# A change to a kernel

A Trainium2 kernel in raw Bass. Each change is traced through the code before it is run; then its result is given, and at the end why.

## The inputs

From the reference program:

~~~python
D_MODEL = 1024
BATCH = 1
SEQ = 512
DEPTH = 2
N_EVEN = (DEPTH + 1) // 2
N_ODD = DEPTH // 2
A_HEADS = 8
HEAD_DIM = 64
A_WIDTH = A_HEADS * HEAD_DIM
ATTN_BLOCK = 128
B_WIDTH = D_MODEL // 2
B_BLOCKS = 8
B_BLOCK_DIM = B_WIDTH // B_BLOCKS
CONV_WIDTH = 4
RG_C = 8.0
IN_AB = 3 * A_WIDTH + A_HEADS + 2 * B_WIDTH
C_WIDTH = 2 * D_MODEL
C_GROUPS = 8
C_GROUP_DIM = C_WIDTH // C_GROUPS
C_CHUNK = 128
MEM_LEN = 256
X_HEADS = 4
X_HEAD_DIM = D_MODEL // X_HEADS
N_GROUPS = 4
EXPERTS_PER_GROUP = 8
N_EXPERTS = N_GROUPS * EXPERTS_PER_GROUP
TOP_K = 2
D_EXPERT = D_MODEL // 2
EPS = 1e-6
kernel_name = "hybrid_fox_rglru_gmlp_hmoe"
~~~

The reference program's inputs, by name, type and shape:

~~~text
x: float32 [1, 512, 1024]
mem: float32 [1, 256, 1024]
norm_mix: float32 [2, 1024]
norm_cross: float32 [2, 1024]
norm_mem: float32 [2, 1024]
norm_ffn: float32 [2, 1024]
ab_w_in: float32 [1, 1024, 2568]
ab_f_bias: float32 [1, 8]
ab_q_gain: float32 [1, 64]
ab_k_gain: float32 [1, 64]
ab_conv_w: float32 [1, 4, 512]
ab_conv_b: float32 [1, 512]
ab_wa: float32 [1, 8, 64, 64]
ab_ba: float32 [1, 512]
ab_wx: float32 [1, 8, 64, 64]
ab_bx: float32 [1, 512]
ab_lambda: float32 [1, 512]
ab_w_out: float32 [1, 1024, 1024]
c_w_in: float32 [1, 1024, 4096]
c_b_in: float32 [1, 4096]
c_v_gain: float32 [1, 2048]
c_w_s: float32 [1, 8, 128, 128]
c_b_s: float32 [1, 8, 128]
c_w_out: float32 [1, 2048, 1024]
x_wq: float32 [2, 1024, 1024]
x_wkv: float32 [2, 1024, 2048]
x_wo: float32 [2, 1024, 1024]
x_q_gain: float32 [2, 256]
x_k_gain: float32 [2, 256]
moe_wg: float32 [2, 1024, 4]
moe_bg: float32 [2, 4]
moe_we: float32 [2, 1024, 32]
moe_be: float32 [2, 32]
moe_w_gate: float32 [2, 32, 1024, 512]
moe_w_up: float32 [2, 32, 1024, 512]
moe_w_down: float32 [2, 32, 512, 1024]
~~~

## The kernel

This version passes the check below. Parts that the changes do not touch are left out, as marked.

~~~python
from contextlib import ExitStack
import concourse.bass as bass
from concourse import mybir
F32 = mybir.dt.float32
F32R = mybir.dt.float32r
U32 = mybir.dt.uint32
I32 = mybir.dt.int32
ACT = mybir.ActivationFunctionType
ALU = mybir.AluOpType
AX = mybir.AxisListType
P = 128
D = 1024
KD = D // P
T = 512
TM = T // P
MEM = 256
MM = MEM // P
LAYERS = 2
# ... lines 19 to 29 left out
C_GROUPS, C_DIM = 8, 256
GROUPS, PER_GROUP = 4, 8
EXPERTS = GROUPS * PER_GROUP
FE = 512
KF = FE // P
SLOTS = 64
# ... lines 36 to 38 left out
PAIRS = EXPERTS // 2
BATCHES = PAIRS // 2
STAGES = 6
OVER = 26
# ... lines 43 to 55 stand in the diff
THIN = (KD - 1) * 2 * ROUTES + ROUTES + P
STEPS = 4
def dense_plan():
    plan, unit = {}, 0
    for layer in range(LAYERS):
        dense = ([("in", 10), ("out", 4)] if layer % 2 == 0 else [("cin", 16), ("cout", 8)])
        for name, units in dense + [("kv", 6), ("xq", 4), ("kv3", 2), ("xo", 4)]:
            plan[name, layer] = (unit, units)
            unit += units
        plan["moe", layer] = (unit, EXPERTS * 6)
        unit += EXPERTS * 6
    return plan
PLAN = dense_plan()
def filled(b):
    return SLOTS if b < 2 else CAP
def by_expert(ap, n):
    return ap.rearrange("p (e s) -> p e s", s=SLOTS)[:, :, 0:n]
def ring_plan():
    where, nth, last, prev, loads = {}, {}, {}, {}, [0] * (MOE_RING + 1)
    for (name, layer), (u0, n) in PLAN.items():
        if name == "moe":
            for s in range(RING, MOE_RING + 1):
                last.pop(s, None)
        for unit in range(u0, u0 + n):
# ... lines 80 to 86 stand in the diff
    return where, nth, prev
SLOT, NTH_LOAD, USED_BY = ring_plan()
STEP0 = {}
# ... lines 90 to 98 left out
def round_plan():
    names, half = [], {}
    for l in range(LAYERS):
# ... lines 102 to 126 left out
        names += [("route", l, 0), ("logits", l, 0), ("rank", l, 0), ("total", l, 0)]
        half["route", l, 0] = 0
# ... lines 129 to 135 left out
    return {name: i for i, name in enumerate(names)}, half, nth
# ... lines 137 to 149 left out
for _name, _parts, _shape in (("fbias", A_HEADS, (1,)), ("qg", A_DIM, (1,)), ("kg", A_DIM, (1,)),
                              ("convw", P, (4, CONV)), ("convb", P, (4,)), ("bab", P, (4,)), ("bxb", P, (4,)),
                              ("lam", P, (4,)), ("xqg", P, (LAYERS, 2)), ("xkg", P, (LAYERS, 2)),
                              ("gcol", P, (LAYERS, KD)), ("ub", P, (16,)), ("vg", P, (16,)),
                              ("rbias", P, (LAYERS, GROUPS + EXPERTS))):
# ... lines 155 to 159 left out
def program(nc, A, out):
    ctx = ExitStack()
    with ctx:
# ... lines 163 to 169 left out
        def sb(name, shape, dt=F32, over=None, skip=0):
            if over is None:
                off = at[0]
                at[0] += -(-width(shape) // 32) * 32
            else:
                off = spot[over][0] + skip
                assert skip + width(shape) <= spot[over][1], (name, over)
            spot[name] = (off, width(shape))
            return nc.alloc_sbuf_tensor_at(name, shape, dt, offset=off)
# ... lines 179 to 181 left out
        ring = sb("ring", [P, RING, UNIT])
# ... lines 183 to 185 left out
        slot6 = sb("slot6", [P, UNIT], over="split_buf")
        acts = sb("acts", [P, 8192])
        ah = sb("ah", [P, KD, T], F32R, over="acts")
        al = sb("al", [P, KD, T], F32R, over="acts", skip=16384)
        nat = sb("nat", [P, 2, D])
        slot7 = sb("slot7", [P, UNIT], over="nat")
        gain = sb("gain", [P, 2, D])
        slot8 = sb("slot8", [P, UNIT], over="gain")
        ident = sb("ident", [P, P])
        before = sb("before", [P, P], F32R)
# ... lines 196 to 199 left out
        iota = sb("iota", [P, SLOTS])
        ids = sb("ids", [P, EXPERTS])
        fold = sb("fold", [2 * ROUTES, ROUTES])
# ... lines 203 to 208 stand in the diff
        mean, vnorm, rnorm, epsn = (norms[:, j, :, :] for j in range(4))
        gcols = sb("gcols", [P, 3 * LAYERS * KD])
        rx = sb("rx", [P, TM])
        xms = sb("xms", [P, 2, TM])
        xrs = sb("xrs", [P, TM])
        grow = sb("grow", [P, LAYERS, KD])
# ... lines 215 to 218 left out
        slot9 = sb("slot9", [P, UNIT], over="work")
        extra = sb("extra", [P, 16384])
# ... lines 221 to 240 left out
        gstage = sb("gstage", [LAYERS * KD, P], over="work", skip=7168)
        gstage2 = sb("gstage2", [2 * LAYERS * KD, P], over="work", skip=7680)
# ... lines 243 to 245 left out
        E = 1024
# ... lines 247 to 254 left out
        pt0 = sb("pt0", [P, PT_COLS], over="acts", skip=8 * E)
        pt1 = sb("pt1", [P, PT_COLS], over="acts", skip=24 * E)
        pt2 = sb("pt2", [P, PT_COLS], over="nat")
        pt3 = sb("pt3", [P, PT_COLS], over="extra", skip=56 * E)
        negcr = sb("negcr", [P, T], F32R, over="nat", skip=5 * E)
# ... lines 260 to 262 left out
        qn = sb("qn", [P, TM, A_W], over="nat")
# ... lines 264 to 272 left out
        v1 = sb("v1", [P, TM, C_W], over="extra", skip=0)
        uT = sb("uT", [P, 16, T], over="extra", skip=32 * E)
        gh = sb("gh", [P, 16, T], F32R, over="acts")
# ... lines 276 to 282 stand in the diff
        mem = sb("mem", [P, MM, D], over="nat")
        mem_junk = sb("mem_junk", [P, D], over="wblk")
        mh = sb("mh", [P, KD, MEM], F32R, over="extra", skip=0)
# ... lines 286 to 291 left out
        ptX = [sb(f"ptX{h}", [P, MM, T], over="extra", skip=4 * h * E) for h in range(2)]
# ... lines 293 to 307 left out
        emask = sb("emask", [P, TM, EXPERTS], over="extra", skip=23 * E)
        sel = sb("sel", [P, 2, TM, EXPERTS], over="extra", skip=24 * E)
        cnt = sb("cnt", [P, TM, EXPERTS], F32R, over="extra", skip=26 * E)
        rt1 = sb("rt1", [P, TM, EXPERTS], over="extra", skip=27 * E)
        rt2 = sb("rt2", [P, TM, EXPERTS], over="extra", skip=27 * E + 512)
        tab = sb("tab", [P, EXPERTS, TM, 2], over="extra", skip=9 * E)
# ... lines 314 to 317 left out
        xg = sb("xg", [P, 2, KD, 4 * SLOTS], over="extra", skip=12 * E)
        yh = sb("yh", [P, D], F32R, over="acts", skip=0)
        yl = sb("yl", [P, D], F32R, over="acts", skip=4 * E)
        selT = sb("selT", [P, 2, T], F32R, over="acts", skip=8 * E)
        selr = sb("selr", [P, 2, T], over="acts", skip=8 * E)
        rank_src = sb("rank_src", [P, TM, P], over="acts", skip=8 * E)
        weight_src = sb("weight_src", [P, TM, P], over="acts", skip=10 * E)
        scale_src = sb("scale_src", [P, TM, P], over="split_buf", skip=10 * E)
        wtmp = sb("wtmp", [P, T], over="split_buf", skip=10 * E)
        weight_rows = sb("weight_rows", [P, T], over="split_buf", skip=8 * E)
        rank_rows = sb("rank_rows", [P, T], over="extra", skip=30 * E)
        scale_rows = sb("scale_rows", [P, T], over="thin_w")
# ... lines 330 to 341 stand in the diff
        ps = ctx.enter_context(nc.psum_tensor("ps", [P, 8, 512], F32))
        ring_full = [sem(f"ring_full{i}") for i in range(MOE_RING + 1)]
        wh_ready, wl_ready, w_used = sem("wh_ready"), sem("wl_ready"), sem("w_used")
# ... lines 345 to 358 left out
        S = {n: sem(n) for n in (
# ... lines 360 to 363 left out
            "gains_loaded gains_loaded2 gains_turned gains_ready f_scaled k_rounded k_copied gb_scaled u_scaled u_out blocks_loaded mem_loaded spatial_done v_pre v_out vbias_loaded bs_loaded v_scaled ws_loaded ws_masked ws_turned wsT_ready gt_ready gt_hi gt_lo "
            "g_sub g_exp e_sub e_exp cnt_ready tab_ready "
            "small_scaled x_half xt_turned xt_hi xt_lo half_squares x_rstd xn_hi xn_lo xn_low lg_copied oh_tile oh_ready x_gathered xg_ready rows_src rows_turned rows_ready selT_ready wcol_ready silu_done "
            "h_ready hT_done hT_ready yh_ready y_split mixed y_added half_down half_mixed half_out"
        ).split()}
        over_full = [sem(f"over_full{l}") for l in range(LAYERS)]
        over_step = [sem(f"over_step{l}") for l in range(LAYERS)]
# ... lines 371 to 373 left out
        x_in = A["x"].rearrange("b (m p) d -> p (b m) d", p=P)
        x_out = out.rearrange("b (m p) d -> p (b m) d", p=P)
        mem_in = A["mem"].rearrange("b (m p) d -> p (b m) d", p=P)
# ... lines 377 to 379 left out
        def dense_unit(name, l, u):
            if name == "cout":
                c, part = divmod(u, 4)
                return kcols(A["c_w_out"][0], 512 * c, 512)[:, 4 * part:4 * part + 4], 512
            c = u // 2
            w, col = {"in": (A["ab_w_in"][0], IN_COL[c % 5]),
                      "out": (A["ab_w_out"][0], 512 * c),
                      "cin": (A["c_w_in"][0], 512 * ((c + 4) % 8)),
                      "kv": (A["x_wkv"][l], 512 * c),
                      "kv3": (A["x_wkv"][l], 512 * 3),
                      "xq": (A["x_wq"][l], 512 * c),
                      "xo": (A["x_wo"][l], 512 * c)}[name]
# ... lines 392 to 395 left out
        def expert_unit(l, q, j):
            stage, p = divmod(j, 2)
            if stage < 4:
                w = A["moe_w_gate" if stage < 2 else "moe_w_up"]
                src = w[l][bass.ds(q * 2 + p, 1)].rearrange("a (p k) f -> p (a k) f", p=P)
                return src[:, 4 * (stage % 2):4 * (stage % 2) + 4], 512
            src = A["moe_w_down"][l][bass.ds(q * 2 + p, 1)].rearrange("a (p k) f -> p (a k) f", p=P)
            return src[:, 2 * (stage - 4):2 * (stage - 4) + 2], 1024
        def units_before(unit):
            dense = sum(min(max(unit - u, 0), n) for (name, _), (u, n) in PLAN.items() if name != "moe")
# ... lines 406 to 412 stand in the diff
        def by_row(v):
            return v.rearrange("p (c k) -> p k c", k=KD)
        def half_by_row(v, c):
# ... lines 416 to 436 left out
        def wait_taken(eng, name):
            eng.wait_ge(taken[HALF[name]], NTH[name] + 1)
# ... lines 439 to 444 left out
        def gain_of_step(t):
            for (name, l), t0 in STEP0.items():
                if t0 <= t < t0 + STEPS * PLAN[name, l][1]:
                    if name not in GAIN_OF:
                        return None
                    at_ = (KINDS.index(GAIN_OF[name]) * LAYERS + l) * KD + (t - t0) % KD
                    return gcols[:, at_:at_ + 1]
            raise AssertionError(t)
        def split_hi(act, pos, upto):
            for t in range(pos, upto):
                unit, s = unit_of_step(t)
# ... lines 456 to 458 left out
                if s == 0:
                    act.wait_ge(ring_full[SLOT[unit]], 16 * NTH_LOAD[unit])
                after(act, w_used, t - STAGE + 1)
                act.activation(wh[:, t % STAGE, :], ring[:, SLOT[unit], 512 * s:512 * (s + 1)],
                               ACT.Copy, **({} if g is None else dict(scale=g))).then_inc(wh_ready, 1)
            return max(pos, upto)
        def split_lo(dve, pos, upto):
            for t in range(pos, upto):
                unit, s = unit_of_step(t)
                dve.wait_ge(wh_ready, t + 1)
                g = gain_of_step(t)
                if g is None:
                    dve.tensor_tensor(wl[:, t % STAGE, :], ring[:, SLOT[unit], 512 * s:512 * (s + 1)],
                                      wh[:, t % STAGE, :].bitcast(F32), ALU.subtract).then_inc(wl_ready, 1)
                else:
                    dve.scalar_tensor_tensor(out=wl[:, t % STAGE, :], in0=ring[:, SLOT[unit], 512 * s:512 * (s + 1)], scalar=g,
# ... lines 475 to 496 left out
        def _(sp):
            def free_slot(unit, l):
                user = USED_BY[unit]
# ... lines 500 to 505 left out
                elif SLOT[unit] == RING:
                    sp.wait_ge(w_used, STEPS * units_before(unit)[0])
                elif SLOT[unit] == RING + 1:
                    sp.wait_ge(acc_done, PLAIN["nmem", l, MM - 1] + 1)
                    sp.wait_ge(squares, nats_upto("mem", l))
                elif SLOT[unit] == RING + 2:
                    sp.wait_ge(S["rec_ready"], 4)
                elif SLOT[unit] == RING + 3:
# ... lines 514 to 520 stand in the diff
                src, cols = dense_unit(name, l, u - PLAN[name, l][0])
                sp.dma_start(slot(u, cols), src).then_inc(ring_full[SLOT[u]], 16)
            sp.dma_start(x[:, 0, :], x_in[:, 0, :]).then_inc(x_loaded[0], 16)
# ... lines 524 to 526 left out
            for (name, l), (u0, n) in PLAN.items():
# ... lines 528 to 531 left out
                for q in range(PAIRS):
                    for j in range(2 * STAGES):
# ... lines 534 to 536 left out
                        sp.dma_start(slot(u, cols), src).then_inc(ring_full[SLOT[u]], 16)
                if l + 1 < LAYERS:
# ... lines 539 to 541 left out
                with sp.If(n > CAP):
                    with sp.Fori(1, PASSES) as c:
                        with sp.If(n > c * CAP):
                            sp.wait_ge(stage_used, STAGES * PAIRS * (l + 1))
                            with sp.Fori(0, PAIRS) as e:
                                for part, k in enumerate((0, 10, 12)):
                                    sp.wait_ge(over_step[l], c * (OVER * PAIRS) + e * OVER + (1 - OVER * PAIRS + k))
                                    for j in range(4):
                                        src, cols = expert_unit(l, e, 4 * part + j)
                                        sp.dma_start(slot(u0 + OVER_AT[j], cols), src).then_inc(over_full[l], 16)
# ... lines 552 to 555 left out
            for m in range(TM):
                sp.wait_ge(S["half_out"], TM * (LAYERS - 1) + m + 1)
# ... lines 558 to 560 left out
        def _(pe):
# ... lines 562 to 565 left out
            def dense(name, l, c, hi, lo, flip=False, rows=TM, ready=None, between={}, k0=0, lead=None):
# ... lines 567 to 569 left out
                def step(k, tiles):
                    for m in tiles:
                        for i, (w, a) in enumerate(((wh, hi), (wl, hi), (wh, lo))):
# ... lines 573 to 596 left out
            def idle_products(bank, n):
                for _ in range(n):
                    pe.matmul(ps[:, bank, :].rearrange("p (a n) -> p a n", n=P), identr[:, :],
                              identr[:, :].unsqueeze(1).to_broadcast([P, TM, P]), start=True, stop=True)
# ... lines 601 to 636 left out
            def thin_f(l):
                b = begin(("f", l, 0))
                pe.wait_ge(S["small_lo"], 1)
                for k in range(KD):
                    for i, (part, a) in enumerate(((0, ah), (1, ah), (0, al))):
# ... lines 642 to 645 left out
                pe.transpose(ps[:, b + 2, 0:2 * LAYERS * KD], gstage2[:, :], ident[0:2 * LAYERS * KD, 0:2 * LAYERS * KD])
                norm_row(l, b + 1).then_inc(acc_done, 1)
            def x_turn(l, c, m):
# ... lines 649 to 655 left out
                for j in range(4):
                    mm = pe.transpose(ps[:, bank, j * P:(j + 1) * P], x[:, m, (4 * c + j) * P:(4 * c + j + 1) * P], ident[:, :])
                mm.then_inc(S["xt_turned"], 1)
            def first_turns(l):
                begin(("route", l, 0))
                for m in range(TM):
                    x_turn(l, 0, m)
            def routing(l):
# ... lines 664 to 683 left out
                for m in range(TM):
                    if m < TM - 1:
                        pe.wait_ge(S["lg_copied"], (TM - 1) * l + m + 1)
                    else:
                        wait_taken(pe, ("route", l, 0))
# ... lines 689 to 695 stand in the diff
                for m in range(1, TM):
                    mm = pe.matmul(ps[:, b, m * EXPERTS:TM * EXPERTS], ones[:, :], flat[:, 0:(TM - m) * EXPERTS],
                                   start=False, stop=(m == TM - 1))
                mm.then_inc(acc_done, 1)
                b = begin(("total", l, 0))
                for m in range(TM):
                    mm = pe.matmul(ps[:, b, 0:EXPERTS], ones[:, :], cnt[:, m, :], start=(m == 0), stop=(m == TM - 1))
                mm.then_inc(acc_done, 1)
                idle_products(first_bank(("rank", l, 0)) + 2, 5)
            def fox(l):
                def c_turn():
                    b = begin(("cT", l, 0))
                    pe.wait_ge(S["negc_ready"], 1)
                    for j in range(TM):
                        mm = pe.transpose(ps[:, b, j * A_HEADS:(j + 1) * A_HEADS], negc[:, j * P:(j + 1) * P],
                                          ident[0:A_HEADS, 0:A_HEADS])
                    mm.then_inc(acc_done, 1)
                def heads_turn(name, src, n):
                    b = begin((name, l, 0))
                    pe.wait_ge(heads_ready, n)
                    for g in range(A_PAIRS):
                        for m in range(TM):
                            mm = pe.transpose(ps[:, b + g, m * P:(m + 1) * P], src[:, m, g * P:(g + 1) * P], ident[:, :])
# ... lines 719 to 721 left out
                def tops(r):
                    def run():
# ... lines 724 to 728 left out
                        for t, i in enumerate(tiles):
# ... lines 730 to 733 left out
                        for t, i in enumerate(tiles):
# ... lines 735 to 741 left out
                def m_turn():
                    b = begin(("mT", l, 0))
                    wait_taken(pe, ("top", l, 3))
                    for i in range(TM):
                        mm = pe.transpose(ps[0:A_HEADS, b, i * P:(i + 1) * P], nmax[:, i * A_HEADS:(i + 1) * A_HEADS],
                                          ident[:, :])
# ... lines 748 to 803 left out
            def gmlp(l):
# ... lines 805 to 814 left out
                def spatial(r):
                    def run():
                        if r == 0:
                            begin(("mix", l, 0))
                            pe.wait_ge(S["v_scaled"], TM)
                            pe.wait_ge(S["wsT_ready"], 1)
# ... lines 821 to 967 left out
            def down(part, w):
                for k in range(2 * part, 2 * part + 2):
                    for half in range(2):
                        for p in range(2):
                            mm = pe.matmul(ps[p * SLOTS:(p + 1) * SLOTS, Y + half, :],
                                           hT[:, k, p * SLOTS:(p + 1) * SLOTS], w(p)[:, k % 2, 512 * half:512 * (half + 1)],
                                           start=(k == 0), stop=(k == KF - 1))
                return mm
            def experts(l):
                u0 = PLAN["moe", l][0]
                q0, b0 = PAIRS * l, BATCHES * l
                for side in range(2):
                    half_taken(pe, ("total", l, 0), side)
                def unit(q, stage, p):
                    return u0 + 2 * STAGES * q + 2 * stage + p
                def loaded(q, stage):
                    for p in range(2):
                        u = unit(q, stage, p)
                        pe.wait_ge(ring_full[SLOT[u]], 16 * NTH_LOAD[u])
                    return lambda p: slot(unit(q, stage, p), 512 if stage < 4 else 1024)
                def do_gather(b, block, bank):
                    if block == 0:
                        pe.wait_ge(S["oh_ready"], b0 + b + 1)
                    if bank == GATHER:
                        after(pe, S["xg_ready"], 4 * (b0 + b) + block)
# ... lines 993 to 995 left out
                def first_gathers():
# ... lines 997 to 1005 left out
                    for m in range(TM):
                        if m < TM - 1:
                            pe.wait_ge(S["oh_tile"], (TM - 1) * l + m + 1)
                        else:
                            pe.wait_ge(S["oh_ready"], b0 + 1)
# ... lines 1011 to 1020 left out
                def turn_rows():
                    pe.wait_ge(S["rows_src"], l + 1)
                    for bank, src in ((ROW_BANKS[0], rank_src), (ROW_BANKS[1], weight_src), (ROW_BANKS[2], scale_src)):
                        for m in range(TM):
                            mm = pe.transpose(ps[:, bank, m * P:(m + 1) * P], src[:, m, :], ident[:, :])
# ... lines 1026 to 1033 stand in the diff
                            pe.wait_ge(S["y_split"], 2 * (q0 + q) + half + 1)
                            mm = mix_half(q, 0, bank, half)
                    else:
# ... lines 1037 to 1040 left out
                def do_hidden(q, bank, part):
                    if bank == GATE:
                        pe.wait_ge(S["xg_ready"], 4 * (b0 + q // 2) + 2 * part + 2)
                        if part == 0:
                            after(pe, S["silu_done"], q0 + q)
                    elif part == 0:
                        after(pe, S["h_ready"], q0 + q)
                        pe.wait_ge(S["wcol_ready"], q0 + q + 1)
# ... lines 1049 to 1062 left out
                def last_mix(q):
                    pe.wait_ge(S["selT_ready"], q0 + q + 1)
                    pe.wait_ge(S["y_added"], 4 * (q0 + q))
                    for half in range(2):
                        pe.wait_ge(S["y_split"], 2 * (q0 + q) + half + 1)
                        for m in range(TM):
                            for i, a in enumerate((yh, yl)):
# ... lines 1070 to 1072 left out
                def pair(q):
# ... lines 1074 to 1076 left out
                        do_hidden(q, GATE, 0)
                    if q == 0:
                        all_taken(pe, ("nmix", l + 1, 0))
# ... lines 1080 to 1092 stand in the diff
                    if q:
                        do_mix(q - 1, 2, Y)
                    pe.wait_ge(S["h_ready"], q0 + q + 1)
                    after(pe, S["hT_ready"], q0 + q)
                    hidden_T().then_inc(S["hT_done"], 1)
                    if q:
                        do_mix(q - 1, 3, MIX)
# ... lines 1100 to 1105 left out
                    if more:
                        do_gather(b + 1, 2 * (q % 2) + 1, GATHER)
                    else:
# ... lines 1109 to 1114 stand in the diff
                pe.wait_ge(S["tab_ready"], l + 1)
                n = pe.value_load(mosti[0:1, 0:1], min_val=0, max_val=T)
                pair(PAIRS - 1)
                with pe.If(n > CAP):
                    pe.wait_ge(S["y_added"], TM * PAIRS * (l + 1))
                    with pe.Fori(1, PASSES) as c:
                        with pe.If(n > c * CAP):
                            with pe.Fori(0, PAIRS) as e:
# ... lines 1123 to 1126 left out
                                for k in range(KD):
                                    for m in range(TM):
                                        for i, a in enumerate((xnh, xnl)):
                                            mm = pe.matmul(ps[:, MIX + k // 4, k % 4 * P:(k % 4 + 1) * P],
# ... lines 1131 to 1138 left out
                                hidden_in(GATE, 0, 0, 0, lambda p: slot(u0 + OVER_AT[p], 512))
                                hidden_in(GATE, 0, 0, 1, lambda p: slot(u0 + OVER_AT[2 + p], 512)).then_inc(over_step[l], 1)
                                pe.wait_ge(over_step[l], at_(11))
                                fetched(1)
                                hidden_in(UP, 0, 0, 0, lambda p: slot(u0 + OVER_AT[p], 512))
                                hidden_in(UP, 0, 0, 1, lambda p: slot(u0 + OVER_AT[2 + p], 512)).then_inc(over_step[l], 1)
# ... lines 1145 to 1148 left out
                                down(0, lambda p: slot(u0 + OVER_AT[p], 1024))
                                down(1, lambda p: slot(u0 + OVER_AT[2 + p], 1024)).then_inc(over_step[l], 1)
                                for m in range(TM):
                                    pe.wait_ge(over_step[l], at_(18 + 2 * m))
                                    mix(0, m, MIX).then_inc(over_step[l], 1)
# ... lines 1154 to 1157 left out
            for l in range(LAYERS):
                if l == 0:
                    idle_turns(6, 4)
                    pe.wait_ge(S["gains_loaded"], 16)
                    pe.transpose(ps[:, 7, 0:LAYERS * KD], gstage[:, :], ident[0:LAYERS * KD, 0:LAYERS * KD])\
# ... lines 1163 to 1174 left out
        def _(act):
# ... lines 1176 to 1202 left out
            def tile_hi(name, dst, m, kts, k0=0):
                b = round_done(act, name)
                src = ps[:, b:b + -(-kts // 4), :].rearrange("p a (k n) -> p (a k) n", n=P)
                act.activation(dst[:, k0:k0 + kts, m * P:(m + 1) * P], src, ACT.Copy).then_inc(hi_ready, 1)
# ... lines 1207 to 1232 left out
            def fox(l, square):
# ... lines 1234 to 1247 left out
                def c_keys():
                    b = round_done(act, ("cT", l, 0))
                    act.activation(ckey[:, :], ps[:, b, 0:TM * A_HEADS], ACT.Copy).then_inc(took(("cT", l, 0)), 1)
# ... lines 1251 to 1254 left out
                def q_out():
# ... lines 1256 to 1260 left out
                    act.activation(negcr[0:A_HEADS, :], negc[:, :], ACT.Copy).then_inc(S["c_rows"], 1)
# ... lines 1262 to 1276 left out
                act.activation(negm[0:A_HEADS, :], ps[0:A_HEADS, b, :], ACT.Copy).then_inc(took(("mT", l, 0)), 1)
# ... lines 1278 to 1307 left out
                def output_hi(g):
                    act.wait_ge(S["fo_copied"], g + 1)
                    act.activation(ah[:, g, :], ov[:, g % 2, :], ACT.Copy).then_inc(S["fo_hi"], 1)
                def rec_his():
                    act.wait_ge(S["fo_done"], A_PAIRS - 1)
                    for m in range(4):
                        act.wait_ge(S["rec_ready"], m + 1)
                        act.activation(ah[:, 4 + m, :], gbT[:, m, :], ACT.Copy).then_inc(S["rec_hi"], 1)
# ... lines 1316 to 1327 left out
            def gmlp(l, square):
# ... lines 1329 to 1350 left out
                def gated_hi(*kts):
                    def run():
                        for kt in kts:
                            act.wait_ge(S["gt_ready"], kt + 1)
                            act.activation(gh[:, kt, :], gt[:, kt % 2, :], ACT.Copy).then_inc(S["gt_hi"], 1)
# ... lines 1356 to 1362 left out
            def cross(l):
# ... lines 1364 to 1394 left out
                def copies(n):
# ... lines 1396 to 1399 left out
                    act.activation(ptX[h % 2][:, :, i * P:(i + 1) * P],
                                   ps[:, PT_BANK[n % 2], 0:MEM].rearrange("p (j n) -> p j n", n=P),
                                   ACT.Copy).then_inc(S["pt_copied"], 1)
                def output_hi(h, part):
                    act.wait_ge(S["o_done"], h0 + h + 1)
                    act.activation(ah[:, 2 * h + part, :], ps[:, O_BANK + part, :], ACT.Copy).then_inc(S["o_hi"], 1)
# ... lines 1406 to 1425 left out
                def high(c, m):
                    act.wait_ge(S["xt_turned"], n + TM * c + m + 1)
                    bank = m if c == 0 else m % 3
                    act.activation(ah[:, 4 * c:4 * c + 4, m * P:(m + 1) * P],
                                   ps[:, bank, :].rearrange("p (k n) -> p k n", n=P), ACT.Copy).then_inc(S["xt_hi"], 1)
# ... lines 1431 to 1446 left out
            def xn_high(c, m):
                act.activation(half_row(xnh[:, m, :], c), half_by_row(x[:, m, :], c), ACT.Copy).then_inc(S["xn_hi"], 1)
            def small_hi(l):
                act.wait_ge(S["small_scaled"], l + 1)
                act.activation(thin_view(0), wsmall[:, :, :], ACT.Copy).then_inc(S["small_hi"], 1)
            def silu():
                return act.activation(sg[:, :], ps[:, GATE, :], ACT.Silu, scale=wcol[:, 1:2])
            def hidden_copy():
                return act.activation(hT[:, :, :], ps[:, TURN, :].rearrange("p (k n) -> p k n", n=P), ACT.Copy)
            def results_hi():
                return act.activation(yh[:, :], ps[:, Y:Y + 2, :].rearrange("p a n -> p (a n)"), ACT.Copy)
            def result_hi(half):
                return act.activation(yh[:, 512 * half:512 * (half + 1)], ps[:, Y + half, :], ACT.Copy)
            def experts(l):
# ... lines 1461 to 1466 stand in the diff
                act.activation(ex[:, :, :], ed[:, :, :], ACT.Exp).then_inc(S["e_exp"], 1)
                def gathered(b, block, bank):
                    act.wait_ge(S["x_gathered"], 4 * (b0 + b) + block + 1)
                    for kk in range(2):
                        k = 2 * block + kk
                        n = filled(b)
                        ins = act.activation(by_expert(xg[:, b % 2, k, :], n), by_expert(ps[:, bank, kk * 256:(kk + 1) * 256], n),
                                             ACT.Copy, scale=grow[:, l, k:k + 1])
                    ins.then_inc(S["xg_ready"], 1)
                def pair(q):
                    b = q // 2
                    more = b + 1 < BATCHES
                    act.wait_ge(stage_used, STAGES * (q0 + q) + 2)
# ... lines 1480 to 1489 stand in the diff
                    after(act, stage_used, STAGES * (q0 + q))
                    hidden_copy().then_inc(S["hT_ready"], 1)
                    after(act, S["mixed"], 4 * (q0 + q))
                    if q + 1 == PAIRS:
                        if l + 1 < LAYERS:
# ... lines 1495 to 1513 left out
                with act.If(n > CAP):
                    with act.Fori(1, PASSES) as c:
                        with act.If(n > c * CAP):
                            with act.Fori(0, PAIRS) as e:
                                at_ = lambda k: c * (OVER * PAIRS) + e * OVER + (1 - OVER * PAIRS + k)
                                act.wait_ge(over_step[l], at_(4))
                                for k in range(KD):
                                    ins = act.activation(xg[:, 0, k, 0:P], ps[:, MIX + k // 4, k % 4 * P:(k % 4 + 1) * P],
                                                         ACT.Copy, scale=grow[:, l, k:k + 1])
# ... lines 1523 to 1533 left out
            for i, kind in enumerate(KINDS):
                act.dma_start(gstage[:, :] if i == 0 else gstage2[LAYERS * KD * (i - 1):LAYERS * KD * i, :],
                              A["norm_" + kind].rearrange("l (k p) -> (l k) p", p=P))\
                   .then_inc(S["gains_loaded2" if i else "gains_loaded"], 16)
            for l in range(LAYERS):
# ... lines 1539 to 1548 left out
            for m in range(TM):
                act.wait_ge(S["y_added"], TM * (PAIRS * LAYERS - 1) + m + 1)
# ... lines 1551 to 1553 left out
        def _(dve):
# ... lines 1555 to 1569 left out
            def norm(kind, l):
                if l == 0:
                    dve.wait_ge(S["gains_turned"], 1)
                    dve.tensor_copy(gcols[:, 0:LAYERS * KD], ps[:, 7, 0:LAYERS * KD]).then_inc(S["gains_ready"], 1)
# ... lines 1574 to 1853 left out
            def cross(l):
# ... lines 1855 to 1937 left out
                for m in range(TM):
                    ins = dve.tensor_copy(lgT[:, m * P:(m + 1) * P], ps[0:2 * ROUTES, b, m * P:(m + 1) * P])
                    ins.then_inc(S["lg_copied"] if m < TM - 1 else took(("route", l, 0)), 1)
# ... lines 1941 to 1946 left out
            def route(l):
# ... lines 1948 to 2053 left out
            def experts(l):
                q0, b0 = PAIRS * l, BATCHES * l
# ... lines 2056 to 2069 left out
                def slot_rows(q):
# ... lines 2071 to 2077 left out
                    dve.scalar_tensor_tensor(out=wtmp[:, :], in0=rows, scalar=number, in1=scale_rows[:, :], op0=ALU.is_equal,
                                             op1=ALU.mult, accum_out=wcol[:, 1:2]).then_inc(S["wcol_ready"], 1)
                    dve.wait_ge(S["wcol_ready"], q0 + q + 1)
                    dve.tensor_scalar(selT[:, q % 2, :], rows, number, None, ALU.is_equal).then_inc(S["selT_ready"], 1)
# ... lines 2082 to 2084 left out
                def hide(q):
                    dve.wait_ge(stage_used, STAGES * (q0 + q) + 4)
                    dve.wait_ge(S["silu_done"], q0 + q + 1)
                    dve.wait_ge(S["wcol_ready"], q0 + q + 1)
# ... lines 2089 to 2134 left out
                with dve.If(n > CAP):
                    split_table()
                    with dve.Fori(1, PASSES) as c:
                        with dve.If(n > c * CAP):
                            dve.tensor_scalar(iotac[:, :], iotac[:, :], float(CAP), None, ALU.add)
                            dve.drain()
                            with dve.Fori(0, PAIRS) as e:
# ... lines 2142 to 2159 left out
                                for m in range(TM):
                                    dve.wait_ge(over_step[l], at_(19 + 2 * m))
                                    add(m, MIX).then_inc(over_step[l], 1)
# ... lines 2163 to 2174 left out
        def _(pool):
# ... lines 2176 to 2180 left out
            pool.dma_start(wsmall[:, :, 0:A_HEADS], kcols(A["ab_w_in"][0], 3 * A_W, A_HEADS)).then_inc(S["small_loaded0"], 16)
            link(pool.memset(halfp[:, :], -0.5))
            link(pool.memset(ident[:, :], 0.0))
            link(pool.affine_select(out=ident[:, :], in_=ident[:, :], compare_op=ALU.not_equal, fill=1.0, base=0,
                               pattern=[[-1, P]], channel_multiplier=1))
# ... lines 2186 to 2210 left out
            def constants():
# ... lines 2212 to 2215 left out
                link(pool.affine_select(out=causal[:, :], in_=causal[:, :].bitcast(F32), compare_op=ALU.is_ge, fill=-BIG, base=0,
                                        pattern=[[-1, P]], channel_multiplier=1))
                link(pool.affine_select(out=before[:, :], in_=ones[:, :].bitcast(F32), compare_op=ALU.is_ge, fill=0.0, base=-1,
                                        pattern=[[1, P]], channel_multiplier=-1))
                link(pool.iota(iota[:, :], pattern=[[1, SLOTS]], base=1, channel_multiplier=0,
                               allow_small_or_imprecise_dtypes=True))
                link(pool.memset(iota[:, CAP:SLOTS], -BIG))
                link(pool.iota(slot_no[:, 0:1], pattern=[[0, 1]], base=1, channel_multiplier=1,
                               allow_small_or_imprecise_dtypes=True))
                link(pool.tensor_scalar(slot_no[SLOTS:P, 0:1], slot_no[SLOTS:P, 0:1], -float(SLOTS), None, ALU.add))
                link(pool.tensor_scalar(slot_no[:, 1:2], slot_no[:, 0:1], CAP + 0.5, -BIG, ALU.is_ge, ALU.mult))
                link(pool.tensor_tensor(slot_no[:, 0:1], slot_no[:, 0:1], slot_no[:, 1:2], ALU.add))
                link(pool.iota(ids[:, :], pattern=[[1, EXPERTS]], base=0, channel_multiplier=0,
                               allow_small_or_imprecise_dtypes=True))
                pool.engine_nop().then_inc(consts_ready, 1)
            pool.dma_start(small[:, 0:PACKED], A["packed"]).then_inc(params, 16)
            for e in range(2):
                pool.dma_start(qkg[e * A_DIM:(e + 1) * A_DIM, :], A["packed"][0:A_DIM, PACK["qg"][0]:PACK["qg"][0] + 2])\
                    .then_inc(params, 16)
            pool.dma_start(grow[:, :, :], A["norm_ffn"].rearrange("l (p k) -> p l k", k=KD)).then_inc(params, 16)
            for l in range(LAYERS):
# ... lines 2237 to 2239 left out
                if l % 2 == 0:
                    pool.dma_start(wblk[:, :, :, :].rearrange("p a m n -> p (a m n)"), A["blocks"])\
# ... lines 2242 to 2250 left out
                else:
                    round_done(pool, ("nmix", l, TM - 1))
                    pool.dma_start(vbias[:, :], row_bcast(A["c_b_in"][0, C_W:2 * C_W], C_W)).then_inc(S["vbias_loaded"], 16)
                    pool.dma_start(bs[:, :, :], A["c_b_s"][0].rearrange("(a g) t -> a g t", a=1)
                                   .to_broadcast([P, C_GROUPS, P])).then_inc(S["bs_loaded"], 16)
# ... lines 2256 to 2268 left out
                power(2 * TM, "cross", TM)
                pool.wait_ge(S["o_copied"], 2 * X_HEADS * (l + 1))
                pool.dma_start(wsmall[:, :, 0:GROUPS], A["moe_wg"][l].rearrange("(k p) n -> p k n", p=P))\
# ... lines 2272 to 2277 stand in the diff
                    xn_low(l, 0, m)
                for m in range(TM):
# ... lines 2280 to 2292 stand in the diff
    import numpy as np
    a = {n: np.asarray(inputs[n]) for n in inputs}
    arrays = {n: np.ascontiguousarray(a[n]) for n in _BIG}
# ... lines 2296 to 2308 left out
    for name, key in (("xqg", "x_q_gain"), ("xkg", "x_k_gain"), ("gcol", "norm_ffn")):
        put(name, np.concatenate([cols(a[key][l]) for l in range(LAYERS)], axis=1))
# ... lines 2311 to 2313 left out
    for j, key in enumerate(("ab_wa", "ab_wx")):
# ... lines 2315 to 2329 left out
~~~

## The check

Each version is built for the chip and then run in the instruction-level simulator with its race detector on. The run must end, and the outputs must be finite and agree with the reference within bounds. A version can fail by a data race, a semaphore race, a deadlock, NaN or inf, wrong values, a read of memory that it has not written, or a refusal by the build. The simulator fills memory that was never written with NaN and refuses most reads of bytes that still belong to an earlier tile. The race detector takes semaphore waits and drains, with what follows from them, as order. Queue order serves between TensorE's matmuls and transposes, except in the row-tile case below; on another engine it does not order a compute instruction's write after an earlier compute instruction's read, whatever the distance. It also counts as data races, when nothing orders them, two engines on one PSUM bank and 32-partition quadrant, reads included; two matmuls from different row tiles of one tiling mode into one bank and quadrant; and two Pool instructions in which different Q7 cores both read or both write the same 16 partitions, the cores being counted from each operand's start partition. A wait on an engine's compute instruction covers its earlier compute instructions. Most reads of SBUF or PSUM bytes last written under another tensor's name are refused, padding included.

## Change 1, to the kernel above

~~~diff
--- before.py
+++ after.py
@@ -43,13 +43,15 @@
 GATE, UP, TURN, Y, GATHER, MIX, SEL = 0, 1, 2, 3, 5, 6, 5
 FIRST_BANKS = (GATHER, Y, MIX + 1, TURN)
 ROW_BANKS = (GATHER, Y, Y + 1)
+WS_BANKS = (1, 6)
 LAST_MIX = ((6, 7, 5, 1), (2, 4, 3, 0))
 RING = 6
-MOE_RING = 11
-MOE_ORDER = (0, 1, 2, 3, 4, 5, 8, 6, 7, 9, 10)
-AHEAD = 4
+MOE_RING = 12
+MOE_ORDER = (0, 1, 2, 3, 4, 5, 8, 6, 7, 9, 10, 11)
+AHEAD = 0
+ONCE_AT = 11
 ONCE = MOE_RING
-OVER_AT = (0, 1, 2, 3)
+OVER_AT = (1, 2, 3, 4)
 UNIT = 2048
 STAGE = 3
 ROUTES = GROUPS + EXPERTS
@@ -80,7 +82,7 @@
             s = (unit + AHEAD * layer) % RING
             if name == "moe":
                 i = unit - u0
-                s = ONCE if i == MOE_RING else MOE_ORDER[(i - (i > MOE_RING)) % MOE_RING]
+                s = ONCE if i == ONCE_AT else MOE_ORDER[(i - (i > ONCE_AT)) % MOE_RING]
                 s = (u0 + AHEAD * layer + s) % RING if s < RING else s
             loads[s] += 1
             where[unit], nth[unit], prev[unit], last[s] = s, loads[s], last.get(s), unit
@@ -203,6 +205,7 @@
         halfp = sb("halfp", [P, 32])
         columns_of = sb("columns_of", [P, 8])
         onecol, slot_no = columns_of[:, 0:1], columns_of[:, 1:3]
+        wcol = columns_of[:, 4:6]
         ss = sb("ss", [P, 32])
         rstd = sb("rstd", [P, 32])
         norms = sb("norms", [P, 4, 3, TM])
@@ -276,7 +279,7 @@
         gl = sb("gl", [P, 16, T], F32R, over="extra", skip=32 * E)
         vbias = sb("vbias", [P, 2048], over="nat")
         wsT = sb("wsT", [P, C_GROUPS, P], over="wblk")
-        wsn = sb("wsn", [P, C_GROUPS, P], over="acts", skip=28 * E)
+        wsn = sb("wsn", [P, C_GROUPS, P], over="extra", skip=28 * 1024)
         bs = sb("bs", [P, C_GROUPS, P], over="work", skip=4096)
         gt = sb("gt", [P, 2, T], over="work")
         vjunk = sb("vjunk", [P, T], over="extra", skip=36 * E)
@@ -330,12 +333,12 @@
         oh = sb("oh", [P, 2, TM, 4 * SLOTS], F32R, over="acts", skip=12 * E)
         sg = sb("sg", [P, FE], over="acts", skip=20 * E)
         hh = sb("hh", [P, FE], over="acts", skip=22 * E)
-        hT = sb("hT", [P, KF, 2 * SLOTS], over="acts", skip=24 * E)
-        tabw = sb("tabw", [P, EXPERTS, TM, 4], F32R, over="extra", skip=28 * E)
-        wcol = sb("wcol", [P, 2], over="acts", skip=26 * E)
+        hT = sb("hT", [P, KF, 2 * SLOTS], over="extra", skip=28 * E)
+        tabw = sb("tabw", [P, EXPERTS, TM, 4], F32R, over="nat")
         iotac = sb("iotac", [P, SLOTS], over="extra", skip=10 * E)
         slot10 = sb("slot10", [P, UNIT], over="extra")
-        slot11 = sb("slot11", [P, UNIT], over="acts")
+        slot11 = sb("slot11", [P, UNIT], over="acts", skip=24 * E)
+        once = sb("once", [P, UNIT], over="acts")
         lgT = sb("lgT", [2 * ROUTES, T], over="extra", skip=12 * E)
         xnl = sb("xnl", [P, TM, D], F32R, over="extra", skip=32 * E)
         xnh = sb("xnh", [P, TM, D], F32R, over="extra", skip=48 * E)
@@ -406,7 +409,7 @@
             return dense, unit - dense
         def slot(unit, cols):
             s = SLOT[unit]
-            mine = ring[:, s, :] if s < RING else (slot6, slot7, slot8, slot9, slot10, slot11)[s - RING][:, :]
+            mine = ring[:, s, :] if s < RING else (slot6, slot7, slot8, slot9, slot10, slot11, once)[s - RING][:, :]
             return mine.rearrange("p (k n) -> p k n", n=cols)
         def thin_view(part):
             return thin_w[:, 0:KD * 2 * ROUTES].rearrange("p (k n) -> p k n", n=2 * ROUTES)[:, :, part * ROUTES:(part + 1) * ROUTES]
@@ -514,7 +517,7 @@
                     sp.wait_ge(S["pt_done"], N_ITEMS * (l + 1))
                 elif SLOT[unit] == RING + 4:
                     sp.wait_ge(S["o_done"], X_HEADS * (l + 1))
-                elif SLOT[unit] == ONCE:
+                elif SLOT[unit] in (RING + 5, ONCE):
                     sp.wait_ge(acc_done, PLAIN["route", l, 0] + 1)
             def load_dense(name, l, u):
                 free_slot(u, l)
@@ -689,7 +692,12 @@
                     mm = pe.matmul(ps[:, b, m * P:m * P + ROUTES], lgT[:, m * P:(m + 1) * P], fold[:, :], start=True, stop=True)
                 mm.then_inc(acc_done, 1)
                 b = begin(("rank", l, 0))
-                idle_products(b + 2, 19)
+                if l + 1 < LAYERS:
+                    pe.wait_ge(S["ws_masked"], 1)
+                    for g in range(C_GROUPS):
+                        mm = pe.transpose(ps[:, WS_BANKS[g // 4], (g % 4) * P:(g % 4 + 1) * P], wsn[:, g, :], ident[:, :])
+                    mm.then_inc(S["ws_turned"], 1)
+                idle_products(b + 2, 15 if l + 1 < LAYERS else 19)
                 pe.wait_ge(S["cnt_ready"], l + 1)
                 flat = cnt[:, :, :].rearrange("p m e -> p (m e)")
                 mm = pe.matmul(ps[:, b, 0:TM * EXPERTS], before[:, :], flat, start=True, stop=False)
@@ -1026,8 +1034,6 @@
                         mm.then_inc(S["rows_turned"], 1)
                 def do_mix(q, m, bank):
                     if m == 0:
-                        if q == 0 and l + 1 < LAYERS:
-                            pe.wait_ge(S["wsT_ready"], 1)
                         pe.wait_ge(S["selT_ready"], q0 + q + 1)
                         after(pe, S["y_added"], 4 * (q0 + q))
                         for half in range(2):
@@ -1080,13 +1086,6 @@
                         turn_rows()
                     do_hidden(q, GATE, 1)
                     do_hidden(q, UP, 0)
-                    if q == 0 and l + 1 < LAYERS:
-                        pe.wait_ge(S["selT_ready"], q0 + 1)
-                        pe.wait_ge(S["ws_masked"], 1)
-                        pe.wait_ge(S["xg_ready"], 4 * b0 + 4)
-                        for g in range(C_GROUPS):
-                            mm = pe.transpose(ps[:, MIX + g // 4, (g % 4) * P:(g % 4 + 1) * P], wsn[:, g, :], ident[:, :])
-                        mm.then_inc(S["ws_turned"], 1)
                     do_hidden(q, UP, 1)
                     if more:
                         do_gather(b + 1, 2 * (q % 2), GATHER)
@@ -1109,6 +1108,8 @@
                         do_hidden(q + 1, GATE, 0)
                     do_mix(q, 0, MIX)
                     do_mix(q, 1, Y)
+                if l + 1 < LAYERS:
+                    pe.wait_ge(S["wsT_ready"], 2)
                 first_gathers()
                 for q in range(PAIRS - 1):
                     pair(q)
@@ -1461,6 +1462,11 @@
                 q0, b0 = PAIRS * l, BATCHES * l
                 for m in range(TM):
                     xn_high(1, m)
+                if l + 1 < LAYERS:
+                    act.wait_ge(S["ws_turned"], 1)
+                    for j, bank in enumerate(WS_BANKS):
+                        act.activation(wsT[:, 4 * j:4 * j + 4, :], ps[:, bank, :].rearrange("p (g n) -> p g n", n=P),
+                                       ACT.Copy).then_inc(S["wsT_ready"], 1)
                 act.wait_ge(S["g_sub"], l + 1)
                 act.activation(gee[:, :, :], ge[:, :, :], ACT.Exp).then_inc(S["g_exp"], 1)
                 act.wait_ge(S["e_sub"], l + 1)
@@ -1480,10 +1486,6 @@
                     act.wait_ge(S["wcol_ready"], q0 + q + 1)
                     after(act, S["h_ready"], q0 + q)
                     silu().then_inc(S["silu_done"], 1)
-                    if q == 0 and l + 1 < LAYERS:
-                        act.wait_ge(S["ws_turned"], 1)
-                        act.activation(wsT[:, :, :], ps[:, MIX:MIX + 2, :].rearrange("p a (g n) -> p (a g) n", n=P),
-                                       ACT.Copy).then_inc(S["wsT_ready"], 1)
                     if more:
                         gathered(b + 1, 2 * (q % 2), GATHER)
                     act.wait_ge(S["hT_done"], q0 + q + 1)
@@ -2272,6 +2274,11 @@
                     .then_inc(S[f"small_loaded{l + 1}"], 16)
                 pool.dma_start(wsmall[:, :, GROUPS:36], A["moe_we"][l].rearrange("(k p) n -> p k n", p=P))\
                     .then_inc(S[f"small_loaded{l + 1}"], 16)
+                if l + 1 < LAYERS:
+                    pool.dma_start(wsn[:, :, :], A["c_w_s"][0].rearrange("g t s -> t g s")).then_inc(S["ws_loaded"], 16)
+                    pool.wait_ge(S["ws_loaded"], 16)
+                    pool.affine_select(out=wsn[:, :, :], in_=wsn[:, :, :], compare_op=ALU.is_ge, fill=0.0, base=0,
+                                       pattern=[[0, C_GROUPS], [-1, P]], channel_multiplier=1).then_inc(S["ws_masked"], 1)
                 pool.wait_ge(S["half_squares"], 2 * TM * l + TM)
                 link(pool.tensor_scalar(xms[:, 0, :], xms[:, 0, :], EPS, None, ALU.add))
                 for m in range(2, TM):
@@ -2280,13 +2287,6 @@
                     pool.wait_ge(S["half_squares"], 2 * TM * l + TM + m + 1)
                     link(pool.tensor_tensor(xrs[:, m:m + 1], xms[:, 0, m:m + 1], xms[:, 1, m:m + 1], ALU.add))
                     pool.tensor_tensor(xrs[:, m:m + 1], xrs[:, m:m + 1], halfp[:, 0:1], ALU.pow).then_inc(S["x_rstd"], 1)
-                if l + 1 < LAYERS:
-                    wait_taken(pool, ("route", l, 0))
-                    pool.dma_start(wsn[:, :, :], A["c_w_s"][0].rearrange("g t s -> t g s")).then_inc(S["ws_loaded"], 16)
-                    pool.wait_ge(S["ws_loaded"], 16)
-                    pool.wait_ge(S["wcol_ready"], 1)
-                    pool.affine_select(out=wsn[:, :, :], in_=wsn[:, :, :], compare_op=ALU.is_ge, fill=0.0, base=0,
-                                       pattern=[[0, C_GROUPS], [-1, P]], channel_multiplier=1).then_inc(S["ws_masked"], 1)
 _BIG = ["x", "mem", "norm_mix", "norm_cross", "norm_mem", "norm_ffn", "ab_w_in", "ab_w_out", "c_w_in", "c_b_in",
         "c_w_s", "c_b_s", "c_w_out", "x_wq", "x_wkv", "x_wo", "moe_wg", "moe_we", "moe_w_gate", "moe_w_up", "moe_w_down"]
 def layout(inputs):
~~~

### Trace

1. The hunks in order:
- Constants: `WS_BANKS = (1, 6)`; `MOE_RING` 11 to 12; slot 11 joins `MOE_ORDER`; `AHEAD` 4 to 0; `ONCE_AT = 11`; `OVER_AT` to (1,2,3,4).
- `ring_plan`: the single-use slot is picked by `ONCE_AT`; `ONCE` is now 12.
- `wcol` becomes `columns_of[:, 4:6]`.
- `wsn` moves from acts 28E to extra 28E.
- `hT` moves from acts to extra 28E, `tabw` from extra 28E to nat; `slot11` moves to acts 24E; `once` is new at acts 0.
- `slot()` gains `once`; `free_slot` covers `RING + 5` and `ONCE`.
- PE: the eight `wsn` transposes move from pair 0 to `routing`, into banks 1 and 6; the `wsT_ready` wait moves ahead of `first_gathers` and asks for 2.
- ACT: the `wsT` copy moves to the head of `experts`, as two copies.
- Pool: the load and mask of `wsn` move ahead of the `half_squares` waits.

2. Ring plan. For i = 0..10 the slot is `MOE_ORDER[i]`; i = 11 takes 12; i = 12 takes position 11, which is slot 11; i = 13 takes position 0. The last, i = 191, takes 190 mod 12 = 10. `last.pop` runs over 6..12, so each layer's first load of slots 6 to 12 has no user and takes the `elif` chain; 11 and 12 both meet `in (RING + 5, ONCE)`. `slot` indexes seven tensors with s − 6 = 0..6, and `ring_full` has 13 entries. All indices fit.

3. Does slot 11 (acts bytes 24E to 32E, E = 1024) meet a live buffer? `al` covers 16E to 32E. The load waits for `acc_done` of the route round, after the products that read `al`. In the experts phase the printed acts names, besides `slot11` itself, are `once` and `yh`/`yl` 0–8E, `selT`, `selr`, `rank_src` and `weight_src` 8–12E, `oh` 12–20E, `sg` 20–22E, `hh` 22–24E. The former tenants `hT`, `wcol` and `wsn` have all left. In layer 1, `al` is rewritten only after x has passed the last mix, behind every PE read of slot 11. The suspicion closes.

4. Is `once` at acts 0–8E safe against `yh` and `yl`? Unit i = 11 is pair 0, stage 5, p = 1, read by `down(1)`. `yh` is copied from the Y banks after those products. It is loaded once per layer, so nothing lands there later.

5. Could SP deadlock on i = 11 or 12? Both wait on route, which needs only units issued earlier in unit order. Pair 0 starts after route, so the wait is met.

6. `hT` and `wsn` share extra 28E: `hT` is 4·128·4 = 2048 bytes, 28E–30E; `wsn` is 4096 bytes, 28E–32E; `rank_rows` is 30E–32E. `xg` is 12E + 16E = 28E and stops at the border; `rt2` ends at 28E; `xnl` begins at 32E. `wsn` is last read by the PE transposes in `routing`. ACT writes `hT` after waiting for `hT_done`, a later PE instruction, whose wait covers the earlier ones. `rank_rows` is filled from `turn_rows`, also later on PE. Both are ordered and fully rewritten under their own names.

7. Is extra 28E–32E idle when the Pool DMA writes it? Just before stands `pool.wait_ge(S["o_copied"], 2 * X_HEADS * (l + 1))`, so all eight output parts have been copied, which follows all PE reads of the cross buffers. Slot 10 in extra already relies on the weaker `o_done`. Some cross and routing buffers are in left-out lines; no printed name in that phase occupies 28E–32E. The DMA is waited with `ws_loaded` 16 before the in-place `affine_select`; PE waits `ws_masked` 1.

8. PSUM banks 1 and 6. `x_turn` uses banks m (0..3) for c = 0 and m % 3 (0..2) for c = 1. The route products need `ah` and `al`, thus every reader of those turns, so bank 1 is idle. Half 0 is set for route; the lines that place logits, rank and total are left out. If halves alternate, logits is in banks 4–7, rank in 0–3 and total in 4–7; `begin(logits)` then frees bank 6 from its previous round. The idle products run in `b + 2`, bank 2, and neither rank (0), logits nor total (4) touches 1 or 6. `FIRST_BANKS` is (5, 3, 7, 2), which also misses them.

9. Would rank in half 1 put the idle products on bank 6? It would overwrite the transposes. The printed `half["route", l, 0] = 0` followed by three rounds points to rank in half 0; nothing printed contradicts it.

10. `wsT_ready`: ACT waits `ws_turned` 1, copies bank 1 into `wsT[:, 0:4]` and bank 6 into `wsT[:, 4:8]`, one increment each. PE waits 2 before `first_gathers`, hence before UP (1) and MIX (6) are written. The later wait for 1 in `spatial` is already satisfied on the same engine. All increments come from ACT in order, so no semaphore ambiguity arises. `mem_junk` shares `wblk`; the layer 0 uses precede `ws_turned` through PE.

11. A cycle? Pool needs `o_copied` and a DMA only. PE at the transposes needs route taken and `ws_masked`. ACT then goes on to `g_exp`, DVE to `cnt_ready`, PE to rank. PE's wait for `wsT_ready` 2 sits after its `ws_turned`. No edge goes back. Pool's `x_rstd` comes after the mask, and the mask waits on none of its consumers.

12. The removed waits `selT_ready`, `xg_ready` 4 and `wsT_ready` were guarded by `l + 1 < LAYERS`, so they governed only layer 0. `do_hidden(GATE, part)` keeps its own `xg_ready` wait of 2·part + 2, reaching 4 at part 1, ahead of UP. Bank 6's last foreign reader is the `wsT` copy, covered in step 10.

13. `wcol` on columns 4:6 clears `onecol` (0) and `slot_no` (1:3). Outside the overflow branch DVE writes it through `accum_out`, and readers wait on `wcol_ready`. It stays an SBUF `[P, 1]` scalar operand.

14. `tabw` (32·4·4·4 = 2048 bytes) in nat shares `slot7`. `split_table` runs in the overflow branch, after the last mix, when slot 7's weights are spent. The overflow loads target positions 1..4, in the ring. With `AHEAD` 0 the next layer's first unit, 222, takes slot 0, and 223 takes slot 1. Would the early loads in the left-out lines 539 to 541 reach slot 1? Their number is not printed; a second unit there would collide with `OVER_AT`, and only when an expert exceeds CAP.

15. Legality: transposes read F32 `wsn` and F32 `ident`, each group of four filling 512 fp32, one bank as the Trainium skill's PSUM page limits it. Pool touches only SBUF, in line with that page's rule.

16. The riskiest new access is the pair of transposes into banks 1 and 6 with the `wsT` copies; `pe.wait_ge(S["wsT_ready"], 2)` closes it. Remaining doubt lies in unprinted bank placement and early loads. The forecast is a pass.

Verdict before the run: it passes the check (chance of passing: 73 in 100).

### Result

The version failed with a data race.

~~~text
RaceCondition: Single-core race (core 0)
WRITE(wh_52) without proper synchronization with prior op READ(slot6_54) which is PE instruction #3493, but this WRITE is only synchronized with PE instructions through #3492.
Prior Instruction I-5637 :  PE Matmult wait:S[ring_full7]>=256 out=[dt.float32@ps_set+1536:[[4096, 64], [1, 512]]] in=[dt.float32@slot6_54_set:[[2048, 128], [1, 512]], dt.float32@hT_186_set:[[512, 128], [1, 64]]] start_tensor_calc=True stop_tensor_calc=False tile_size=(128, 64) tile_position=(0, 0) 
Current Instruction I-11666 : ACT Activation wait:S[w_used]>=118 out=[dt.float32r@wh_52_set:[[1536, 128], [1, 512]]] in=[dt.float32@ring_50_set:[[12288, 128], [1, 512]], 0, dt.float32@gcols_76_set+8:[[48, 128], [1, 1]], 0] func=ActivationFunctionType.Copy  update:S[wh_ready]++1
~~~

## Trying a fix

ACT's write of `wh`, after `w_used` 118, is step 120, the first of layer 1. It overlaps `slot6` in `split_buf`, still read by PE #3493; ACT is ordered only through #3492. `ring_full7` 256 is slot 7's sixteenth load. With 12 positions, slot 6 (position 7) last takes i = 188 and slot 7 i = 189: pair 15, stage 4, the `down` products. With 11 positions slot 6 ended at i = 184, stage 2, before `hT_done`, which ACT awaits. The larger `MOE_RING` with unchanged order set this off. Slot 6 must end before `hT_done`. Swapping 6 and 8 puts it at i = 187, stage 3. Slot 8 ends at stage 4; its only reuse wait, `rec_ready`, suggests `gain` is likely idle in layer 1's dense part. An ACT wait would also order it but holds back the split.

~~~diff
--- before.py
+++ after.py
@@ -48,5 +48,5 @@
 RING = 6
 MOE_RING = 12
-MOE_ORDER = (0, 1, 2, 3, 4, 5, 8, 6, 7, 9, 10, 11)
+MOE_ORDER = (0, 1, 2, 3, 4, 5, 6, 8, 7, 9, 10, 11)
 AHEAD = 0
 ONCE_AT = 11
~~~

Slot 6's last read now precedes `hidden_T`, and ACT waits for `hT_done` before it writes `wh`; `wl` follows through `wh_ready`. Load counts and previous users follow from `ring_plan`. SP meets the `w_used` wait one load earlier, after all dense loads, so no cycle arises. The risk is an early layer 1 write to `gain`, or to slots 7, 9 and 10, which also end in pair 15's `down`, in left-out lines. A pass is likely. Chance of passing: 75 in 100.

The patched version passed the check.

The run confirms the diagnosis and the swap in the simulator only; the patched version was not run on a chip. It cures the fault: the order comes from an existing wait. Slot 8's first load now queues behind slot 6's `w_used` wait. That `gain`, and the buffers under slots 7, 9 and 10, are not written before those slots' last reads in `down` rests on left-out lines. The order was not quite "unchanged": change 1 appended 11 to `MOE_ORDER`.

## Why change 1 failed

The check's rule decides: a wait on an engine's compute instruction covers its earlier compute instructions, never its later ones. Before the change, ACT's wait before `hidden_copy` stood behind every slot 6 read; `after(act, S["mixed"], 4 * (q0 + q))` reaches only the mix before `down(0)`.

A chip could compute wrong values: the Trainium skill's overview page calls unsynchronised concurrent access a real hazard, and ACT could overwrite weights that PE is reading.

The trace in hindsight. No step visited the last reader of slot 6. Step 2 ran the new modulus to i = 191 but asked only which wait the first loads take and whether indices fit, and steps 3 and 4 followed only the new tenants of acts. Whether the old ring slots still end at the same stage was not checked. Step 2's claim that for i = 0..10 the slot is `MOE_ORDER[i]` holds for slots 0 to 5 only in layer 0: in layer 1 the moe units begin at 262, which shifts those slots by 4 modulo 6. The printed `slot6 = sb("slot6", [P, UNIT], over="split_buf")`, the `w_used` guard on slot `RING`, and `after(act, w_used, t - STAGE + 1)` show that slot 6 likely shares bytes with the split buffers and that this wait counts split steps, not expert reads. ACT's branch `if q + 1 == PAIRS:` / `if l + 1 < LAYERS:` pointed to next-layer work, in left-out lines, that need not wait for the last `down`. Step 16 was wrong to call the bank 1 and 6 transposes the riskiest access; the write of `wh` was on no list in the trace. Its placing of the remaining doubt in bank placement and early loads, and its forecast of a pass, were wrong as well.

Step 14 left a possible collision of early loads with `OVER_AT` open. The patched version keeps `AHEAD = 0` and that `OVER_AT`, and passed; whether the overflow branch ran is not shown.

To carry over. When a ring's length or order changes, recompute for every slot that overlays another buffer which unit uses it last, and check that the next write of those bytes is ordered, directly or through other waits, after that unit's reads.
